# A change to a kernel

A Trainium2 kernel in raw Bass. Each change is traced through the code before it is run; then its result is given, and at the end why.

## The inputs

From the reference program:

~~~python
D_MODEL = 1024
BATCH = 1
SEQ = 512
DEPTH = 2
GRID_W = 64
CTX_LEN = 256
N_MIXERS = 2
N_MLA_LAYERS = (DEPTH + 1) // 2
N_CONV_LAYERS = DEPTH // 2
MLA_HEADS = 8
QK_NOPE = 128
QK_ROPE = 64
QK_DIM = QK_NOPE + QK_ROPE
V_DIM = 128
Q_LORA = 384
KV_LORA = 256
ROPE_FREQS = QK_ROPE // 4
ROPE_THETA = 10000.0
ATTN_SCALE = QK_DIM ** -0.5
Q_BLOCK = 128
CONV_WIDTH = 3
N_EXPERTS = 16
EC_CAPACITY = 2
D_EXPERT = 1024
EPS = 1e-6
ADA_INIT = 0.5
kernel_name = "hybrid_mla_shortconv_ecmoe_dit"
_drawn_inputs = setup_inputs
def setup_inputs(seed: int = 0) -> dict:
    key = jax.random.key(seed)
    ks = jax.random.split(key, 24)
    def nrm(k, shape, scale):
        return jax.random.normal(k, shape, jnp.float32) * scale
    return {
        "x": nrm(ks[0], (BATCH, SEQ, D_MODEL), 1.0),
        "c": nrm(ks[1], (BATCH, D_MODEL), 1.0),
        "ctx": nrm(ks[2], (BATCH, CTX_LEN, D_MODEL), 1.0),
        "c_ctx": nrm(ks[3], (D_MODEL,), 1.0),
        "norm_mix": 1.0 + nrm(ks[4], (DEPTH, D_MODEL), 0.1),
        "norm_ffn": 1.0 + nrm(ks[5], (DEPTH, D_MODEL), 0.1),
        "ada_w": nrm(ks[6], (DEPTH, D_MODEL, 6 * D_MODEL), ADA_INIT * D_MODEL ** -0.5),
        "ada_b": nrm(ks[7], (DEPTH, 6 * D_MODEL), 0.01),
        "mla_w_in": nrm(ks[8], (N_MLA_LAYERS, D_MODEL, Q_LORA + KV_LORA + QK_ROPE), D_MODEL ** -0.5),
        "mla_q_norm": 1.0 + nrm(ks[9], (N_MLA_LAYERS, Q_LORA), 0.1),
        "mla_w_qb": nrm(ks[10], (N_MLA_LAYERS, Q_LORA, MLA_HEADS * QK_DIM), Q_LORA ** -0.5),
        "mla_kv_norm": 1.0 + nrm(ks[11], (N_MLA_LAYERS, KV_LORA), 0.1),
        "mla_w_kvb": nrm(ks[12], (N_MLA_LAYERS, KV_LORA, MLA_HEADS * (QK_NOPE + V_DIM)), KV_LORA ** -0.5),
        "mla_q_gain": 1.0 + nrm(ks[13], (N_MLA_LAYERS, QK_DIM), 0.1),
        "mla_k_gain": 1.0 + nrm(ks[14], (N_MLA_LAYERS, QK_DIM), 0.1),
        "mla_w_out": nrm(ks[15], (N_MLA_LAYERS, MLA_HEADS * V_DIM, D_MODEL), (MLA_HEADS * V_DIM) ** -0.5),
        "conv_w_in": nrm(ks[16], (N_CONV_LAYERS, D_MODEL, 3 * D_MODEL), D_MODEL ** -0.5),
        "conv_w": nrm(ks[17], (N_CONV_LAYERS, CONV_WIDTH, D_MODEL), CONV_WIDTH ** -0.5),
        "conv_w_out": nrm(ks[18], (N_CONV_LAYERS, D_MODEL, D_MODEL), D_MODEL ** -0.5),
        "router_w": nrm(ks[19], (DEPTH, D_MODEL, N_EXPERTS), D_MODEL ** -0.5),
        "exp_w_gate": nrm(ks[20], (DEPTH, N_EXPERTS, D_MODEL, D_EXPERT), D_MODEL ** -0.5),
        "exp_w_up": nrm(ks[21], (DEPTH, N_EXPERTS, D_MODEL, D_EXPERT), D_MODEL ** -0.5),
        "exp_w_down": nrm(ks[22], (DEPTH, N_EXPERTS, D_EXPERT, D_MODEL), D_EXPERT ** -0.5),
    }
def setup_inputs(seed=0):
    import zlib
    import numpy as np
    out = dict(_drawn_inputs(seed))
    spreads = {}
    factors = {'ctx': 4.267,
     'ada_b': 3.113,
     'mla_q_norm': 8.0,
     'mla_kv_norm': 5.673,
     'mla_q_gain': 8.0,
     'mla_k_gain': 8.0,
     'norm_ffn': 4.217}
    for name, (base, spread) in spreads.items():
        noise = np.random.default_rng([zlib.crc32(name.encode()), seed]).standard_normal(out[name].shape)
        drawn = base * np.exp(spread * noise) if base else spread * noise
        out[name] = __import__('jax').numpy.asarray(drawn.astype(out[name].dtype))
    for name, factor in factors.items():
        out[name] = (out[name] * factor).astype(out[name].dtype)
    return out
~~~

## The kernel

This version passes the check below. Parts that the changes do not touch are left out, as marked.

~~~python
from contextlib import ExitStack
import numpy as np
import concourse.bass as bass
from concourse import mybir
F32 = mybir.dt.float32
U32 = mybir.dt.uint32
ALU = mybir.AluOpType
ACT = mybir.ActivationFunctionType
AX = mybir.AxisListType
P = 128
BANK = 512
GRID_W = 64
# ... lines 13 to 15 left out
class Chain:
    def __init__(self, eng, sem):
        self.eng, self.sem, self.n = eng, sem, 0
    def link(self, ins):
        self.n = self.n + 1
        ins.then_inc(self.sem, 1)
        self.eng.wait_ge(self.sem, self.n)
def wait(eng, sem, n):
    if not (isinstance(n, int) and n <= 0):
        eng.wait_ge(sem, n)
def build(nc, x, c, ctx, c_ctx, norm_mix, norm_ffn, ada_w, ada_b, mla_w_in, mla_q_norm, mla_w_qb,
          mla_kv_norm, mla_w_kvb, mla_q_gain, mla_k_gain, mla_w_out, conv_w_in, conv_w, conv_w_out,
          router_w, exp_w_gate, exp_w_up, exp_w_down, ident_in, rope_in, tok_in, out):
    _, T, D = x.shape
    CX = ctx.shape[1]
    KEYS = CX + T
    KC = D // P
# ... lines 33 to 37 left out
    NOPE = P
    ROPE = QK - NOPE
    RF = ROPE // 4
    HEADS = mla_w_qb.shape[2] // QK
    PAIRS = HEADS // 2
    LAT = mla_w_in.shape[2]
    VD = mla_w_kvb.shape[2] // HEADS - NOPE
    E, FF = exp_w_gate.shape[1], exp_w_gate.shape[3]
    CAP = EC_CAPACITY * T // E
    SCALE = float(QK) ** -0.5
    HALF = D // 2
    SCR = KEYS // 2
# ... lines 50 to 56 stand in the diff
        def sb(name, cols, dt=F32, rows=P):
            return es.enter_context(nc.sbuf_tensor(name, [rows, cols], dt))[:, :]
        def sem(name):
            return es.enter_context(nc.semaphore(name))
        R = [sb(f"ring{n}", KC * FF) for n in range(3)]
        W = sb("work", 24576)
        PS = es.enter_context(nc.psum_tensor("ps", [P, 8, BANK], F32))
        def view(t, lo, *dims):
            n = int(np.prod(dims))
            v = t[:, lo:lo + n]
            if len(dims) == 2:
                v = v.rearrange("p (a b) -> p a b", b=dims[1])
            if len(dims) == 3:
                v = v.rearrange("p (a b c) -> p a b c", b=dims[1], c=dims[2])
            return v
# ... lines 72 to 77 left out
        cond_T = view(sb("cond_T", KC * 32), 0, KC, 32)
        eps = sb("eps", 1)
        ones = sb("ones", 1)
        ada_part = [sb(f"ada_part{n}", BANK) for n in range(2)]
        junk = W[:, 20480:20480 + D]
# ... lines 83 to 110 left out
        rows_in = view(W, 12288, NT, D)
# ... lines 112 to 114 left out
        kvtoks = [view(t, lo, NT, 2 * (NOPE + VD)) for t, lo in ((R[1], 4096), (W, 12288))]
# ... lines 116 to 121 left out
        first_ada = [view((R[0], W)[u // 2], (u % 2) * 2 * GROUP, 2, GROUP) for u in range(FIRST_LOADS)]
        w_in = view(R[2], 0, KC, LAT)
        hT = view(R[1], 0, KC, KEYS)
        junk_in = view(R[1], 6144, D)
        pT = [view(R[0], j * 3072, NT, T) for j in range(2)]
        pT_both = R[0][:, 0:6144].rearrange("p (j a b) -> p j a b", j=2, b=T)
        sqq = view(R[0], 6144, XT, QK)
        sqk = view(R[0], 6144, NT, NOPE)
        q_rot = view(R[0], 7680, XT, 2 * ROPE)
        rtmp = [R[0][:, 6912 + m * 256:7168 + m * 256] for m in range(3)] + [R[1][:, 7936:8192]]
# ... lines 132 to 140 stand in the diff
        SLOT_AT = [(W, 0), (W, SLOT), (W, 2 * SLOT), (R[1], SLOT), (R[0], 0), (R[0], SLOT), (R[1], 0), (R[2], 0), (R[2], SLOT), (W, 20480)]
        ORDER = [list(range(10)), [7, 8, 0, 1, 2, 4, 3, 6, 5, 9]]
        SLOTS = len(SLOT_AT)
        slot_rows = [view(t, lo, 4, FF) for t, lo in SLOT_AT]
        slot_cols = [view(t, lo, KC, HALF) for t, lo in SLOT_AT]
# ... lines 146 to 151 left out
        def loads_of(L, n):
# ... lines 153 to 156 left out
            return before + sum(slot_of(0, m) == sl for m in range(CHUNKS)) + (sl in CONV_SLOT.values()) + (sl in OUT_SLOT)
        def last_use(sl):
            return max(m for m in range(CHUNKS) if slot_of(0, m) == sl)
        def conv_loads(sl):
            return 1 + sum(slot_of(0, m) == sl for m in range(CHUNKS))
        hT1 = slot_cols[HT1_SLOT]
        xnc = view(W, 16384, XT, D)
# ... lines 164 to 181 left out
        def halves_of(u):
# ... lines 183 to 185 left out
            lo, hi = slice(0, KC // 2), slice(KC // 2, KC)
# ... lines 187 to 199 left out
        acc = view(W, 12288, XT, D)
        mo_tmp = view(W, 18432, HALF)
        xT = [view(t, lo, D) for t, lo in ((W, 16384), SLOT_AT[HT1_SLOT])]
        xnt = [view(t, lo + D, D) for t, lo in ((W, 16384), SLOT_AT[HT1_SLOT])]
# ... lines 204 to 210 left out
        cond_in, vec_in, misc_in = sem("cond_in"), sem("vec_in"), sem("misc_in")
        rows_in_s = [sem("ctx_in"), sem("x_in")]
        win_in, whead_in = [sem("win_in0"), sem("win_in1")], sem("whead_in")
        mixw_in = [sem("mla_out_in")]
        xres_in = sem("xres_in")
        half_in = [sem(f"half_in{n}") for n in range(3)]
        slot_in = [sem(f"slot_in{n}") for n in range(SLOTS)]
        silu_c, consts, setup_T, setup_out = (sem(n) for n in ("silu_c", "consts", "setup_T", "setup_out"))
        std_in, xn_in, inT, inT_a, inT_d = (sem(n) for n in ("std_in", "xn_in", "inT", "inT_a", "inT_d"))
        ada_in = [sem(f"ada_in{u}") for u in range(4)]
# ... lines 221 to 227 stand in the diff
            "lat_done", "lat_a", "lat_d", "lat_std", "lat_n", "latT", "latT_d", "krot_ready"))
        proj, proj_a, proj_d, sq_ready, ss_ready, std_ready, rk_ready, kn_ready, krs_ready = (sem(n) for n in (
            "proj", "proj_a", "proj_d", "sq_ready", "ss_ready", "std_ready", "rk_ready", "kn_ready", "krs_ready"))
        qg_ready, qrot_d, qrot_p, trn, trn_a, trn_d = (sem(n) for n in (
            "qg_ready", "qrot_d", "qrot_p", "trn", "trn_a", "trn_d"))
        s_done, nmax, exp_done, p_norm, pT_done, pT_a, pT_d, pv_done, oT_ready = (sem(n) for n in (
            "s_done", "nmax", "exp_done", "p_norm", "pT_done", "pT_a", "pT_d", "pv_done", "oT_ready"))
        dve_step, act_step, pool_step = sem("dve_step"), sem("act_step"), sem("pool_step")
        conv_mm, p1_copied, joined = (sem(n) for n in ("conv_mm", "p1_copied", "joined"))
        h_summed, w_summed, z_ready, x_final = (sem(n) for n in ("h_summed", "w_summed", "z_ready", "x_final"))
        out_stored, w_scaled = sem("out_stored"), sem("w_scaled")
        def layer_sems(*names):
            return [[sem(f"{n}{L}") for L in range(2)] for n in names]
        mo_done, x_new, xT_a, xT_d, part_ps, affT_sb = layer_sems("mo_done", "x_new", "xT_a", "xT_d", "part_ps", "affT_sb")
        sq, r_ok, xn_ready, xT_ps = (sem(n) for n in ("sq", "r_ok", "xn_ready", "xT_ps"))
        part_ok, lg_done, lg_neg, lg_exp, lg_aff, affT_ps = (sem(n) for n in (
            "part_ok", "lg_done", "lg_neg", "lg_exp", "lg_aff", "affT_ps"))
        xn_st0, xn_st1 = layer_sems("xn_st0_", "xn_st1_")
        cst_ps, cst_ok, slots_f, slots_T, slots_ready = (sem(n) for n in ("cst_ps", "cst_ok", "slots_f", "slots_T", "slots_ready"))
        (used, half_used, tok_ok, xs_in0, xs_in1, xs_T, xs_mod, silu_ok, hid_ok, hid_T, hidT_ok,
         y_ok, pick_ok, spread, added) = layer_sems(
            "used", "half_used", "tok_ok", "xs_in0_", "xs_in1_", "xs_T", "xs_mod",
            "silu_ok", "hid_ok", "hid_T", "hidT_ok", "y_ok", "pick_ok", "spread", "added")
        TILES = [CT + t for t in range(XT)] + list(range(CT))
# ... lines 252 to 267 stand in the diff
            lo = (q // 4) * HALF + q % 4
            return rows[:, lo:lo + HALF - 3:4]
        def nth(t, h):
# ... lines 271 to 278 left out
        def _(sp):
            sp.dma_start(rows_in[:, 0:CT, :], ctx[0].rearrange("(t p) d -> p t d", p=P)).then_inc(rows_in_s[0], 16)
            sp.dma_start(rows_in[:, CT:NT, :], x[0].rearrange("(t p) d -> p t d", p=P)).then_inc(rows_in_s[1], 16)
            for u in range(FIRST_LOADS):
                if u == FIRST_LOADS - 1:
                    sp.wait_ge(vec_in, 16 * 11)
                sp.dma_start(first_ada[u], ada_w[0, 2 * u * P:(2 * u + 2) * P, 0:GROUP].rearrange("(k p) n -> p k n", p=P)
                             ).then_inc(ada_in[u], 16)
# ... lines 287 to 289 left out
            def load_mix_bias(L):
                sp.dma_start(gate_mix, ada_b[L:L + 1, 2 * D:3 * D].to_broadcast([P, D])).then_inc(misc_in, 16)
            def load_ffn_bias(L):
                for h in range(2):
                    sp.dma_start(gate_ffn[64 * h:64 * h + 64, :],
                                  ada_b[L:L + 1, 5 * D + HALF * h:5 * D + HALF * (h + 1)].to_broadcast([64, HALF])
# ... lines 296 to 306 left out
            def load_slice(k):
                sp.dma_start(ada_slice[k % 3], ada_w[0, k * P:(k + 1) * P, 2 * D:4 * D]).then_inc(ada_in[k % 3], 16)
            sp.wait_ge(ada_main, FIRST_LOADS)
# ... lines 310 to 313 left out
            for k in range(3, KC):
                sp.wait_ge(slice_added, k - 2)
                load_slice(k)
            sp.wait_ge(lat_done, NT)
            def load_gate(L, h):
# ... lines 319 to 325 stand in the diff
                        else:
                            sp.wait_ge(slice_added, KC + m - 2)
                        sp.dma_start(part_w[m % 4].rearrange("p (l n) -> p l n", l=2),
                                     ada_w[:, m * P:(m + 1) * P, 4 * D:5 * D].rearrange("l p n -> p l n")).then_inc(ada_in[m % 4], 16)
                    sp.wait_ge(slice_added, 2 * KC - 1)
                    load_gate(0, 0)
# ... lines 332 to 350 stand in the diff
                src = w[L, n // 6][half * HALF:(half + 1) * HALF, :].rearrange("(p m) n -> p m n", m=4)
                if n in SPLIT:
                    sp.dma_start(dst[:, 0:2, :], src[:, 0:2, :]).then_inc(half_in[n - SLOTS], 16)
                    sp.wait_ge(used[L], n - SLOTS + 1)
                    sp.dma_start(dst[:, 2:4, :], src[:, 2:4, :]).then_inc(slot_in[slot_of(L, n)], 16)
                else:
                    sp.dma_start(dst, src).then_inc(slot_in[slot_of(L, n)], 16)
            def load_ring(L):
                for n in range(SLOTS, CHUNKS):
                    if n in SPLIT:
                        sp.wait_ge(half_used[L], n - SLOTS + 1)
                    else:
# ... lines 363 to 378 stand in the diff
            sp.wait_ge(mo_done[0], 2 * XT)
            load_chunk(0, 6)
            sp.wait_ge(x_new[0], 2 * XT)
            load_mix_bias(1)
            load_chunk(0, 8)
            load_ring(0)
            def load_conv(m, h):
                sl = CONV_SLOT[m, h]
                sp.dma_start(slot_cols[sl], conv_w_in[0, :, m * D + h * HALF:m * D + (h + 1) * HALF].rearrange("(k p) n -> p k n", p=P)
# ... lines 388 to 402 left out
            load_chunk(1, 0)
            sp.wait_ge(gate_added, 2 * KC)
            load_chunk(1, 1)
# ... lines 406 to 408 left out
            load_chunk(1, 5)
            sp.wait_ge(z_ready, 2 * KC // 2)
            load_ffn_bias(1)
            load_chunk(1, 9)
            sp.wait_ge(mo_done[1], nth(XT - 1, 0))
            load_chunk(1, 7)
            sp.wait_ge(mo_done[1], 2 * XT)
            load_chunk(1, 8)
# ... lines 417 to 419 left out
            load_chunk(1, 6)
# ... lines 421 to 426 left out
        def _(pe):
            mm, tr = nc.tensor.matmul, nc.tensor.transpose
            def ada_slices(bank, src, k0, first, last_k):
                for kk in range(2):
                    for g in range(4):
                        last = mm(PS[32 * g:32 * g + 32, bank, :], cond_T[:, k0 + kk, :], src[:, kk, g * BANK:(g + 1) * BANK],
                                  start=first and kk == 0, stop=last_k and kk == 1)
                return last
# ... lines 435 to 442 stand in the diff
                last.then_inc(ada_main, 1)
            def gate_sum(L, acc_w, bank):
                pe.wait_ge(gate_added, KC * (L + 1))
                for h in range(2):
                    last = mm(PS[64 * h:64 * h + 64, bank, :], ones.to_broadcast([P, 64]), acc_w[:, h * HALF:(h + 1) * HALF],
                              start=True, stop=True)
                last.then_inc(gate_mm, 1)
            def ada_collect(c):
                first = GROUPS[c][0][1]
                sums = ada_part[c % 2]
# ... lines 453 to 489 left out
            pe.wait_ge(ada_rows, 1)
# ... lines 491 to 493 left out
            def low_rank(n):
# ... lines 495 to 504 left out
                for b, lo, hi in cuts:
                    for k in range(KC):
                        if n == 0 and lo == 0:
# ... lines 508 to 510 left out
                        last = mm(PS[:, b, 0:hi - lo], hT[:, k, j * P:(j + 1) * P], w_in[:, k, lo:hi],
# ... lines 512 to 528 left out
                if n >= 1:
                    low_rank_T(n - 1)
            pe.wait_ge(latT_d, XT)
# ... lines 532 to 538 stand in the diff
                    if UNIT_AT[i + 1] <= n < UNIT_AT[i + 2]:
                        pe.wait_ge(proj_d, 5 * (i + 2))
                        pe.wait_ge(unit_added, n)
# ... lines 542 to 548 stand in the diff
                    if n >= 1:
                        pe.wait_ge(oT_ready, 2 * n - 2)
                        wait(pe, pT_a, 8 * (n - 1) + 2 * (min(s, 7) // 2))
                    wait(pe, proj_a, 5 * n + s // 2)
                else:
                    if n >= 1:
                        pe.wait_ge(unit_added, units)
                    if n == 3 and s == 0:
                        pe.wait_ge(ada_rows, 3)
                    wait(pe, proj_d, 5 * n + s // 2)
# ... lines 559 to 567 left out
            def turn(n, groups):
# ... lines 569 to 575 left out
                for g in groups:
                    if g == 0:
                        pe.wait_ge(proj_a, 5 * n + 2)
                        pe.wait_ge(proj_d, 5 * n + 2)
# ... lines 580 to 603 left out
            def pair(i):
                kv = kvtoks[i % 2]
                u = UNIT_AT[i + 1]
                ahead = i + 1 < PAIRS
                def scores(t):
                    if t == 0:
# ... lines 610 to 612 left out
                        if i == 0:
                            pe.wait_ge(unit_added, UNITS_IN[0])
# ... lines 615 to 624 left out
                def probs_T(t):
                    for n, (b, parts) in enumerate(PT_PARTS):
                        pe.wait_ge(p_norm, 8 * i + 2 * t + 1 + max(j for j, q in parts))
                        if n == 1:
                            wait(pe, pT_d, 4 * i + t)
                            pe.wait_ge(trn_d, 4 * i + (5 if t == XT - 1 and ahead else 4))
                        elif n == 2:
# ... lines 632 to 635 left out
                            elif t == 0:
                                pe.wait_ge(unit_added, UNIT_AT[PAIRS] + 2)
                            else:
                                pe.wait_ge(pT_a, 8 * i + 2 * t)
                        else:
                            wait(pe, pT_a, 8 * i + 2 * t)
                            pe.wait_ge(trn_a, 4 * i + (6 if t == XT - 1 and ahead else 4))
# ... lines 643 to 660 left out
                if ahead:
# ... lines 662 to 673 left out
                    project(i + 1, 6, u)
                    project(i + 1, 7, u)
                    project(i + 1, 8, u)
# ... lines 677 to 688 stand in the diff
                    turn(i + 1, range(3, 8))
                    if i == 2:
                        pe.wait_ge(trn_a, 4 * i + 8)
                        ada_collect(2)
                    values(1)
                else:
                    unit(u)
                    unit(u + 1)
                    scores(1)
                    probs_T(0)
# ... lines 699 to 708 stand in the diff
            project(0, 0, 0)
            project(0, 1, 0)
            low_rank_T(NT - 1)
            project(0, 2, 0)
            project(0, 3, 0)
            pe.wait_ge(latT_d, NT)
# ... lines 715 to 727 stand in the diff
                pair(i)
            def mixer_out(L):
                if L == 0:
                    pe.wait_ge(mixw_in[0], 16)
                    pe.wait_ge(unit_added, UNITS)
# ... lines 733 to 749 left out
                def rows(t, h):
# ... lines 751 to 753 left out
                    elif L == 0:
                        pe.wait_ge(pT_a, 8 * PAIRS)
                        pe.wait_ge(pT_d, XT * PAIRS)
# ... lines 757 to 789 left out
                        pe.wait_ge(affT_sb[L], t)
                    tr(PS[0:E, 7, 0:P], aff[:, t, :], ident).then_inc(affT_ps, 1)
                def tile(t):
# ... lines 793 to 798 stand in the diff
                    if t == 0:
                        fold_constant()
# ... lines 801 to 806 left out
                    rows(t, 0)
# ... lines 808 to 814 left out
                rows(1, 1)
# ... lines 816 to 820 left out
                rows(2, 0)
# ... lines 822 to 825 left out
                rows(3, 0)
# ... lines 827 to 829 left out
                rows(2, 1)
# ... lines 831 to 835 left out
                rows(3, 1)
# ... lines 837 to 840 left out
                if L == 0:
                    pe.wait_ge(pT_a, 8 * PAIRS)
# ... lines 843 to 848 stand in the diff
                    gate_sum(1, gate_mix, GATE_BANK)
                pe.wait_ge(slots_f, L + 1)
                tr(PS[:, 7, 0:E], lists[L][3], ident[0:E, 0:E])
                tr(PS[:, 7, E:2 * E], lists[L][4], ident[0:E, 0:E]).then_inc(slots_T, 1)
            def experts(L):
# ... lines 854 to 862 left out
                def halves(bank, lhsT, n0):
                    for j in range(2):
                        n = n0 + j
                        sl = slot_of(L, n)
                        for m in range(4):
# ... lines 868 to 871 left out
                            elif m == 0 or m == 2 and n in SPLIT:
# ... lines 873 to 931 left out
            def conv_product(u, q):
# ... lines 933 to 935 left out
                lo, hi, t0, t1 = slice(0, KC // 2), slice(KC // 2, KC), slice(0, T // 2), slice(T // 2, T)
# ... lines 937 to 946 left out
                for k in range(KC // 2):
                    if n == 0 and k % 2 == 0:
                        pe.wait_ge(inT_d, 8 + k + 2)
                    ins = mm(PS[:, bank_of(u, q), 0:T // 2], left[:, k, :], right[:, k, :], start=k == 0, stop=k == KC // 2 - 1)
                ins.then_inc(conv_mm, 1)
# ... lines 952 to 986 left out
        def _(act):
# ... lines 988 to 998 left out
            for lo, src in vecs:
                act.dma_start(vec_rows[lo:lo + src.shape[0], :], src).then_inc(vec_in, 16)
# ... lines 1001 to 1012 left out
            f(stat[:, 8:8 + NT], stat[:, 0:NT], ACT.Sqrt, bias=eps, scale=1.0 / D).then_inc(std_in, 1)
            act.wait_ge(ada_main, FIRST_LOADS)
            f(ada_part[0], PS[:, ADA_BANK, :], ACT.Copy).then_inc(ada_rows, 1)
# ... lines 1016 to 1041 left out
            def square_q(n, m):
                act.wait_ge(proj_a, 5 * n + 1 + m)
                act.wait_ge(proj_d, 5 * n + 1 + m)
                wait(act, ss_ready, 4 * n + m)
                f(sqq, qtok[:, 2 * m:2 * m + 2, :].rearrange("p t (h n) -> p (t h) n", h=2), ACT.Square).then_inc(sq_ready, 1)
            def square_k(n, m):
                act.wait_ge(proj_a, 5 * n + 3 + 2 * m)
                act.wait_ge(proj_d, 5 * n + 4 + m)
# ... lines 1050 to 1055 left out
            def take_T(n, g):
                act.wait_ge(trn, 8 * n + g + 1)
                if g == 0:
                    ins = f(qT[:, 0, :], PS[:, 4, :], ACT.Copy, scale=gqk)
                elif g == 2:
                    ins = f(qTr, PS[:, 4, :], ACT.Copy)
                elif g == 4:
                    ins = f(kT[:, 1, 0:BANK], PS[:, 4, :], ACT.Copy)
                else:
                    ins = f(kTr[:, 0:BANK], PS[:, 4, :], ACT.Copy)
                ins.then_inc(trn_a, 1)
            def pair(i):
                ahead = i + 1 < PAIRS
# ... lines 1069 to 1131 left out
            def router_part(L):
                def deviation(t):
# ... lines 1134 to 1136 left out
                    f(stat[:, 8 + t:9 + t], stat[:, t:t + 1], ACT.Sqrt, bias=eps, scale=1.0 / D).then_inc(sq, 1)
# ... lines 1138 to 1182 left out
            for t in range(XT):
                act.wait_ge(added[0], XT * (E - 1) + t + 1)
                own.link(f(junk, acc[:, t, :], ACT.Square, accum_out=stat[:, t:t + 1]))
                f(stat[:, 8 + t:9 + t], stat[:, t:t + 1], ACT.Sqrt, bias=eps, scale=1.0 / D).then_inc(x_final, 1)
# ... lines 1187 to 1200 left out
        def _(dve):
            v = nc.vector
            own = Chain(dve, dve_step)
            v.memset(cond_T, 0.0).then_inc(consts, 1)
# ... lines 1205 to 1212 left out
            v.tensor_copy(cond_T[:, :, 0:2], PS[:, 7, 0:2 * KC].rearrange("p (r k) -> p k r", r=2)).then_inc(setup_out, 1)
# ... lines 1214 to 1250 left out
            for g in range(1, KC, 2):
                dve.wait_ge(inT, g + 1)
                v.tensor_scalar(hT[:, g, CX:KEYS], PS[:, T_BANKS[g % 6], :], scl[0][0][:, g, 0:1], modv[0][0][:, 0, g, 0:1],
                                ALU.mult, ALU.add).then_inc(inT_d, 1)
# ... lines 1255 to 1287 left out
            def add_slice(k):
                dve.wait_ge(ada_in[k % 3], 16 * (k // 3 + 2))
                if k == 0:
                    ins = v.tensor_scalar(ada_acc, ada_slice[0], cond_T[:, 0, 0:1], None, ALU.mult)
                else:
                    dve.wait_ge(slice_added, k)
                    ins = v.scalar_tensor_tensor(out=ada_acc, in0=ada_slice[k % 3], scalar=cond_T[:, k, 0:1], in1=ada_acc,
                                                 op0=ALU.mult, op1=ALU.add)
                ins.then_inc(slice_added, 1)
# ... lines 1297 to 1309 left out
            def turn_krot():
# ... lines 1311 to 1322 left out
                own.link(v.tensor_tensor(r4[:, :, :, 1, :], tm[0], tm[1], ALU.add))
                v.tensor_copy(krot[:, CT:NT, :], kraw[:, CT:NT, :]).then_inc(krot_ready, 1)
                dve.wait_ge(krot_ready, 1)
            def take(n, s):
                dve.wait_ge(proj, 10 * n + s + 1)
                dst = qtok[:, s, :] if s < XT else kvtoks[n % 2][:, s - XT, :]
                v.tensor_copy(dst, PS[:, 7, 0:dst.shape[1]]).then_inc(proj_d, 1)
            def add_part(k, half):
                cols = slice(half * GROUP // 2, (half + 1) * GROUP // 2)
                rows = part_w[k % 4][:, cols]
                if half == 0:
                    dve.wait_ge(ada_in[k % 4], 16 * part_loads(k))
                    wait(dve, slice_added, KC + k)
                if k == 0:
                    ins = v.tensor_scalar(rows, rows, cond_T[:, 0, 0:1], None, ALU.mult)
                else:
                    ins = v.scalar_tensor_tensor(out=rows, in0=rows, scalar=cond_T[:, k, 0:1], in1=part_w[(k - 1) % 4][:, cols],
# ... lines 1340 to 1345 stand in the diff
                    dve.wait_ge(gate_in[k // 4], 16 * (L + 1))
                if k == 0:
                    ins = v.tensor_scalar(rows, rows, cond_T[:, 0, 0:1], None, ALU.mult)
                else:
                    dve.wait_ge(gate_added, KC * L + k)
                    ins = v.scalar_tensor_tensor(out=gate_mix if L == 1 and k == KC - 1 else rows, in0=rows, scalar=cond_T[:, k, 0:1],
                                                 in1=gate_w[(k - 1) // 4][:, (k - 1) % 4, :], op0=ALU.mult, op1=ALU.add)
                ins.then_inc(gate_added, 1)
            def take_gate(L, bank):
                dve.wait_ge(gate_mm, L + 1)
                v.tensor_tensor(gate_ffn, PS[:, bank, :], gate_ffn, ALU.add)
            def add_unit(n):
                c, kp = unit_of(n)
                sums = ada_part[c % 2]
                dve.wait_ge(unit_mm, n + 1)
                if kp == 0:
                    dve.wait_ge(ada_sum, c - 1)
                    ins = v.tensor_copy(sums, PS[:, UNIT_BANK[n], :])
                else:
                    dve.wait_ge(unit_added, n)
                    ins = v.tensor_tensor(sums, PS[:, UNIT_BANK[n], :], sums, ALU.add)
                ins.then_inc(unit_added, 1)
            q8 = qtok.rearrange("p t (h n) -> p (t h) n", h=2)
            qr = q8[:, :, NOPE:QK]
            def sum_q(n, m):
                dve.wait_ge(sq_ready, 4 * n + m + 1)
                v.tensor_reduce(smal[:, 12 + 4 * m:16 + 4 * m], sqq, AX.X, ALU.add).then_inc(ss_ready, 1)
# ... lines 1373 to 1383 left out
            def sum_k(n, m):
# ... lines 1385 to 1387 left out
                v.tensor_tensor(ss.rearrange("p (t h) -> p t h", h=2), ss.rearrange("p (t h) -> p t h", h=2),
                                stat[:, 32 + 3 * m:35 + 3 * m].unsqueeze(2).to_broadcast([P, 3, 2]), ALU.add).then_inc(ss_ready, 1)
            def scale(n):
# ... lines 1391 to 1393 left out
                kk = kvtoks[n % 2].rearrange("p t (h n) -> p (t h) n", h=2)[:, :, 0:NOPE]
                v.tensor_tensor(kk, kk, smal[:, 32:44].unsqueeze(2).to_broadcast([P, 2 * NT, NOPE]), ALU.mult).then_inc(kn_ready, 1)
                own.link(v.tensor_scalar(smal[:, 52:60], smal[:, 44:52], -SCALE, None, ALU.mult))
                own.link(v.tensor_scalar(smal[:, 44:52], smal[:, 44:52], SCALE, None, ALU.mult))
            def take_T(n, g):
                dve.wait_ge(trn, 8 * n + g + 1)
                if g == 1:
                    ins = v.tensor_scalar(qT[:, 1, :], PS[:, 5, :], gqk, None, ALU.mult)
                elif g == 3:
                    ins = v.tensor_copy(kT[:, 0, 0:BANK], PS[:, 5, :])
                elif g == 5:
                    ins = v.tensor_copy(kT[:, :, BANK:KEYS], PS[:, 5, :].rearrange("p (a b) -> p a b", a=2))
                else:
                    ins = v.tensor_copy(kTr[:, BANK:KEYS], PS[:, 5, 0:KEYS - BANK])
                ins.then_inc(trn_d, 1)
            def pair(i):
                u = UNIT_AT[i + 1]
                ahead = i + 1 < PAIRS
# ... lines 1412 to 1421 left out
                def take_pT(t):
                    dve.wait_ge(pT_done, 12 * i + 3 * t + 2)
# ... lines 1424 to 1429 stand in the diff
                            add_part(k, 1)
                    if i == 2 and t < 3:
# ... lines 1432 to 1437 left out
                    if ahead and t == 0:
                        take(i + 1, 0)
                    if not ahead and t == 0:
# ... lines 1441 to 1445 left out
                    if ahead and t == 0:
                        sum_q(i + 1, 0)
                    if ahead and t == 1:
                        take(i + 1, 2)
                        sum_q(i + 1, 1)
                    if ahead and t == 2:
                        take(i + 1, 4)
# ... lines 1453 to 1460 stand in the diff
                    take(i + 1, 8)
                    if i == 1:
                        dve.wait_ge(ada_main, FIRST_LOADS + 2)
                        v.tensor_copy(ada_part[0], PS[:, 7, :]).then_inc(ada_rows, 1)
                    if UNITS_IN[i + 1]:
# ... lines 1466 to 1472 left out
                if ahead:
# ... lines 1474 to 1484 left out
            dve.wait_ge(ada_main, FIRST_LOADS + 1)
            v.tensor_copy(ada_part[1], PS[:, ADA_BANK, :]).then_inc(ada_rows, 1)
# ... lines 1487 to 1489 left out
            ada_take(1)
            take(0, 8)
# ... lines 1492 to 1498 stand in the diff
            for i in range(PAIRS):
                pair(i)
            def router_part(L):
# ... lines 1502 to 1507 left out
                def add_mix(t, h):
                    cols = slice(h * HALF, (h + 1) * HALF)
# ... lines 1510 to 1516 left out
                    v.tensor_tensor(row, prod, row, ALU.add).then_inc(x_new[L], 1)
# ... lines 1518 to 1520 left out
                def take_xT(t):
                    dve.wait_ge(xT_ps, 2 * XT * L + nth(t, 1))
                    v.tensor_copy(xT[L][:, HALF:D], PS[:, 5, :]).then_inc(xT_d[L], 1)
# ... lines 1524 to 1558 left out
                    weigh(t)
                    take_gates(t)
                add_mix(0, 0)
# ... lines 1562 to 1567 stand in the diff
                chain(0)
                add_mix(1, 1)
                take_xT(1)
# ... lines 1571 to 1592 left out
                rev = slice(CAP - 1, None, -1)
# ... lines 1594 to 1620 left out
            def experts(L):
# ... lines 1622 to 1639 left out
                def add_rows(e, r):
                    dve.wait_ge(spread[L], 2 * e + r + 1)
                    for t in (2 * r, 2 * r + 1):
                        row = acc[:, t, :].rearrange("p (a b) -> p a b", a=2)
                        b = 4 + 2 * (t % 2)
                        v.tensor_tensor(row, PS[:, b:b + 2, :], row, ALU.add).then_inc(added[L], 1)
# ... lines 1646 to 1663 left out
            def add_last(L, t):
# ... lines 1665 to 1667 left out
                v.tensor_tensor(row, PS[:, b:b + 2, :], row, ALU.add).then_inc(added[L], 1)
# ... lines 1669 to 1674 left out
            def take_conv(half):
                for g in range(KC // 2):
                    dve.wait_ge(inT, 12 + 4 * half + g // 2 + 1)
                    v.tensor_scalar(hT1[:, g, half * T // 2:(half + 1) * T // 2],
                                    PS[:, 4 * half + g // 2, (g % 2) * T // 2:(g % 2 + 1) * T // 2],
                                    scl[1][0][:, g, 0:1], modv[1][0][:, 0, g, 0:1], ALU.mult, ALU.add).then_inc(inT_d, 1)
# ... lines 1681 to 1691 left out
            def row_sums():
                T1, T2, T4 = h_sums
                lo, hi, t0, t1 = slice(0, KC // 2), slice(KC // 2, KC), slice(0, T // 2), slice(T // 2, T)
                dve.wait_ge(inT_d, 16)
                v.tensor_tensor(T1, hT1[:, lo, t1], hT1[:, lo, t0], ALU.subtract).then_inc(h_summed, 1)
# ... lines 1697 to 1699 left out
                v.tensor_tensor(hT1[:, lo, t1], hT1[:, hi, t1], hT1[:, lo, t1], ALU.subtract).then_inc(h_summed, 1)
# ... lines 1701 to 1709 left out
            def join(u):
                m, (a, b) = PART[u % 3], tiles_of(u)
                t0, t1 = slice(0, T // 2), slice(T // 2, T)
                rows = [u_pad[:, n, 1:T + 1] if m == 2 else c_sb[:, n, :] for n in range(2)]
                prod = {q: PS[:, bank_of(u, q), 0:T // 2] for q in LATE}
                def c11():
                    dve.wait_ge(conv_mm, product_no(u, "P2"))
                    dve.wait_ge(p1_copied, u + 1)
                    v.tensor_tensor(rows[0][:, t0], prod["P2"], p1_sb[:, u % 2, :], ALU.add).then_inc(joined, 1)
# ... lines 1719 to 1722 left out
                v.tensor_tensor(u2_sb, prod["P6"], p1_sb[:, u % 2, :], ALU.add).then_inc(joined, 1)
# ... lines 1724 to 1727 left out
                v.tensor_tensor(u3_sb, prod["P7"], u2_sb, ALU.add).then_inc(joined, 1)
                dve.wait_ge(conv_mm, product_no(u, "P5"))
                dve.wait_ge(joined, join_no(u, "U3"))
                v.tensor_tensor(rows[1][:, t1], prod["P5"], u3_sb, ALU.add).then_inc(joined, 1)
                v.tensor_tensor(u4_sb, prod["P5"], u2_sb, ALU.add).then_inc(joined, 1)
# ... lines 1733 to 1737 left out
                v.tensor_tensor(rows[1][:, t0], prod["P4"], u3_sb, ALU.add).then_inc(joined, 1)
# ... lines 1739 to 1746 left out
                v.tensor_tensor(rows[0][:, t1], prod["P3"], u4_sb, ALU.add).then_inc(joined, 1)
# ... lines 1748 to 1782 left out
        def _(pool):
# ... lines 1784 to 1786 left out
            def pair(i):
# ... lines 1788 to 1794 left out
                g.tensor_tensor(o5[:, :, :, 1, :], t8[0], t8[1], ALU.add).then_inc(qrot_p, 1)
# ... lines 1796 to 1821 left out
            pool.wait_ge(ada_out, len(GROUPS))
# ... lines 1823 to 1854 left out
~~~

## The check

Each version is built for the chip and then run in the instruction-level simulator with its race detector on. The run must end, and the outputs must be finite and agree with the reference within bounds. A version can fail by a data race, a semaphore race, a deadlock, NaN or inf, wrong values, a read of memory that it has not written, or a refusal by the build. The simulator fills memory that was never written with NaN and refuses most reads of bytes that still belong to an earlier tile.

## Change 1, to the kernel above

~~~diff
--- before.py
+++ after.py
@@ -50,7 +50,7 @@
     GROUP = 4 * BANK
     FIRST_LOADS = 4
     GROUPS = [((0, 0), (0, 1)), ((0, 2), (0, 3)), ((0, 4), (1, 4)), ((1, 0), (1, 1)), ((1, 2), (1, 3))]
-    UNITS = (len(GROUPS) - 3) * KC // 2
+    UNITS = 6
     assert VD == P and D == FF == 2 * BANK and T == BANK and CAP * 2 == P and D == KC * P and LAT == QL + KVL + ROPE
     es = ExitStack()
     with es:
@@ -132,9 +132,10 @@
         oT = view(R[1], 0, HEADS, T)
         kr_s = view(R[1], 7168, NT, 2 * ROPE)
         mla_out = [view(R[2], h * KC * BANK, KC, BANK) for h in range(2)]
-        ada_buf = [view(R[2], h * 2 * GROUP, 2, GROUP) for h in range(2)]
+        ada_buf = [view(t, lo, 2, GROUP) for t, lo in ((R[2], 0), (R[2], 2 * GROUP), (R[1], 0))]
         ada_acc = R[0][:, 0:GROUP]
         ada_slice = [R[0][:, m * GROUP:(m + 1) * GROUP] for m in (1, 2, 3)]
+        late_w = [view(W, n * GROUP, GROUP) for n in range(4)]
         part_w = [view(R[2], n * GROUP, GROUP) for n in range(4)]
         gate_w = [view(R[2], h * 4 * D, 4, D) for h in range(2)]
         SLOT = 4 * FF
@@ -221,7 +222,7 @@
         unit_mm, unit_added, out_half_in = (sem(n) for n in ("unit_mm", "unit_added", "out_half_in"))
         slice_added = sem("slice_added")
         gate_in, gate_added, gate_mm = [sem("gate_in0"), sem("gate_in1")], sem("gate_added"), sem("gate_mm")
-        unit_in = [sem("unit_in0"), sem("unit_in1")]
+        unit_in = [sem("unit_in0"), sem("unit_in1"), ada_in[3]]
         ada_main, ada_rows, ada_sum, ada_out, mod_ready = (sem(n) for n in (
             "ada_main", "ada_rows", "ada_sum", "ada_out", "mod_ready"))
         lat_done, lat_a, lat_d, lat_std, lat_n, latT, latT_d, krot_ready = (sem(n) for n in (
@@ -252,16 +253,18 @@
         T_BANKS = [0, 1, 3, 6, 4, 5]
         ADA_BANK = 2
         LAT_BANKS = [4, 2]
-        UNITS_IN = [2, 0, 0, 1, 5]
+        UNITS_IN = [3, 0, 0, 0, 3]
         UNIT_AT = [sum(UNITS_IN[:n]) for n in range(len(UNITS_IN))]
-        GATE_AT = UNITS_IN[0]
-        UNIT_BANK = [2, 0, 7] + [7, 6, 7, 7, 7]
+        UNIT_BANK = [2, 0, 1, 7, 6, 7]
+        UNIT_BUF = [0, 1, 2, 0, 1, 1]
         PT_PARTS = [(4, [(0, 0), (0, 1), (0, 2), (0, 3)]), (5, [(0, 4), (0, 5), (1, 4), (1, 5)]),
                     (6, [(1, 0), (1, 1), (1, 2), (1, 3)])]
         assert sum(UNITS_IN) == UNITS == len(UNIT_BANK)
         PART_AT = {(0, 0): 0, (0, 1): 1, (0, 2): 2, (1, 0): 6, (1, 1): 7}
         def part_loads(k):
-            return (4, 4, 3, 1)[k % 4] + k // 4 + 1
+            return (4, 4, 3, 3)[k % 4] + k // 4 + 1
+        def unit_loads(n):
+            return 32 * sum(UNIT_BUF[m] == UNIT_BUF[n] for m in range(n + 1)) + 16 * (UNIT_BUF[n] == 2)
         def unit_of(n):
             return 3 + n // (KC // 2), n % (KC // 2)
         def quarter(rows, q):
@@ -319,7 +322,7 @@
                 sp.dma_start(gate_w[h], ada_w[L, 4 * h * P:4 * (h + 1) * P, 5 * D:6 * D].rearrange("(k p) n -> p k n", p=P)
                              ).then_inc(gate_in[h], 16)
             for n in range(UNITS):
-                if n == GATE_AT:
+                if n == 3:
                     for m in range(KC):
                         if m < 4:
                             sp.wait_ge(unit_mm, m // 2 + 1)
@@ -332,19 +335,19 @@
                     sp.wait_ge(ada_main, FIRST_LOADS + 2)
                     load_gate(0, 1)
                     sp.wait_ge(gate_added, 5)
-                elif n == GATE_AT + 1:
+                elif n == 4:
                     sp.wait_ge(gate_mm, 1)
-                elif n >= 2:
-                    sp.wait_ge(unit_mm, n - 1)
+                elif n == 5:
+                    sp.wait_ge(unit_mm, n)
                 c, kp = unit_of(n)
                 (L, lo), (other, _) = GROUPS[c]
                 for kk in range(2):
-                    rows, buf = slice((2 * kp + kk) * P, (2 * kp + kk + 1) * P), ada_buf[n % 2][:, kk, :]
+                    rows, buf = slice((2 * kp + kk) * P, (2 * kp + kk + 1) * P), ada_buf[UNIT_BUF[n]][:, kk, :]
                     if L == other:
-                        sp.dma_start(buf, ada_w[L, rows, lo * D:lo * D + GROUP]).then_inc(unit_in[n % 2], 16)
+                        sp.dma_start(buf, ada_w[L, rows, lo * D:lo * D + GROUP]).then_inc(unit_in[UNIT_BUF[n]], 16)
                     else:
                         sp.dma_start(buf.rearrange("p (l n) -> p l n", l=2), ada_w[:, rows, lo * D:(lo + 1) * D].rearrange("l p n -> p l n")
-                                     ).then_inc(unit_in[n % 2], 16)
+                                     ).then_inc(unit_in[UNIT_BUF[n]], 16)
             def load_chunk(L, n):
                 w, half = (exp_w_gate, exp_w_up, exp_w_down)[n % 6 // 2], n % 2
                 dst = slot_rows[slot_of(L, n)]
@@ -363,16 +366,19 @@
                         sp.wait_ge(used[L], n - SLOTS + 1)
                     load_chunk(L, n)
             sp.wait_ge(proj, 10 * PAIRS)
-            load_chunk(0, 0)
-            load_chunk(0, 1)
+            for m in range(4):
+                sp.dma_start(late_w[m], ada_w[1, (4 + m) * P:(5 + m) * P, 2 * D:4 * D]).then_inc(ada_in[m], 16)
             for h, done in ((0, mixw_in[0]), (1, out_half_in)):
-                sp.wait_ge(unit_mm, UNITS - 1 + h)
+                sp.wait_ge(unit_mm, (4, 6)[h])
                 sp.dma_start(mla_out[h], mla_w_out[0, :, h * BANK:(h + 1) * BANK].rearrange("(k p) n -> p k n", p=P)
                              ).then_inc(done, 16)
             sp.wait_ge(pv_done, HEADS)
             sp.dma_start(acc, x[0].rearrange("(t p) d -> p t d", p=P)).then_inc(xres_in, 16)
             sp.wait_ge(krs_ready, PAIRS)
-            for n in (2, 3, 4, 5, 9):
+            for n in (2, 3, 4, 5):
+                load_chunk(0, n)
+            sp.wait_ge(ada_main, FIRST_LOADS + 3)
+            for n in (0, 1, 9):
                 load_chunk(0, n)
             sp.wait_ge(mo_done[0], nth(XT - 1, 0))
             load_chunk(0, 7)
@@ -435,8 +441,8 @@
             def ada_product(u):
                 pe.wait_ge(ada_in[u], 16)
                 ada_slices(ADA_BANK, first_ada[u], 2 * u, u == 0, u == FIRST_LOADS - 1).then_inc(ada_main, 1)
-            def slices_sum(c, acc_w, bank):
-                pe.wait_ge(slice_added, c * KC)
+            def slices_sum(slices, acc_w, bank):
+                pe.wait_ge(slice_added, slices)
                 for g in range(4):
                     last = mm(PS[32 * g:32 * g + 32, bank, :], ones.to_broadcast([P, 32]), acc_w[:, g * BANK:(g + 1) * BANK],
                               start=True, stop=True)
@@ -532,7 +538,7 @@
             pe.wait_ge(whead_in, 32)
             pe.wait_ge(ada_out, 1)
             def unit(n):
-                pe.wait_ge(unit_in[n % 2], 32 * (n // 2 + 1))
+                pe.wait_ge(unit_in[UNIT_BUF[n]], unit_loads(n))
                 if n == 1:
                     pe.wait_ge(ada_out, 2)
                 for i in range(PAIRS - 1):
@@ -542,7 +548,7 @@
                 if n >= UNIT_AT[PAIRS]:
                     pe.wait_ge(oT_ready, 2 * PAIRS - 2)
                     pe.wait_ge(unit_added, n - 1 if n == UNIT_AT[PAIRS] + 1 else n)
-                ada_slices(UNIT_BANK[n], ada_buf[n % 2], 2 * unit_of(n)[1], True, True).then_inc(unit_mm, 1)
+                ada_slices(UNIT_BANK[n], ada_buf[UNIT_BUF[n]], 2 * unit_of(n)[1], True, True).then_inc(unit_mm, 1)
             def project(n, s, units):
                 b = 7 - s % 2
                 if s % 2:
@@ -677,12 +683,12 @@
                     project(i + 1, 9, u)
                     if i == 1:
                         pe.wait_ge(proj_d, 5 * (i + 2))
-                        slices_sum(2, part_w[3], 7)
+                        slices_sum(2 * KC, part_w[3], 7)
                     if UNITS_IN[i + 1]:
                         unit(u)
                     turn(i + 1, range(0, 3))
                     if i == 2:
-                        pe.wait_ge(unit_added, u + 1)
+                        pe.wait_ge(proj_d, 5 * (i + 2))
                         gate_sum(0, gate_w[1][:, 3, :], 7)
                     values(0)
                     probs_T(3)
@@ -699,10 +705,8 @@
                     unit(u + 2)
                     scores(2)
                     probs_T(1)
-                    unit(u + 3)
                     scores(3)
                     probs_T(2)
-                    unit(u + 4)
                     values(0)
                     probs_T(3)
                     values(1)
@@ -715,13 +719,13 @@
             for s in range(4, 8):
                 project(0, s, 0)
                 if s == 5:
-                    slices_sum(1, ada_acc, ADA_BANK)
+                    slices_sum(KC, ada_acc, ADA_BANK)
             pe.wait_ge(ada_rows, 2)
             ada_collect(1)
             project(0, 8, 0)
             project(0, 9, 0)
             turn(0, range(0, 3))
-            for n in range(2):
+            for n in range(UNITS_IN[0]):
                 unit(n)
             turn(0, range(3, 8))
             for i in range(PAIRS):
@@ -793,6 +797,9 @@
                     product(t, 0, range(0, 4))
                     if t == 0:
                         constant()
+                        if L == 0:
+                            pe.wait_ge(unit_added, UNITS)
+                            slices_sum(2 * KC + 4, late_w[3], 7)
                     else:
                         rows(t - 1, 1)
                     product(t, 0, range(4, 8))
@@ -843,6 +850,7 @@
                     pe.wait_ge(pT_d, XT * PAIRS)
                     pe.wait_ge(unit_added, UNITS)
                     pe.wait_ge(sq, XT)
+                    pe.wait_ge(ada_rows, 4)
                     ada_collect(PAIRS - 1)
                     ada_collect(PAIRS)
                 else:
@@ -1340,6 +1348,15 @@
                                                  op0=ALU.mult, op1=ALU.add)
                 if half == 1:
                     ins.then_inc(slice_added, 1)
+            def add_late(m):
+                dve.wait_ge(ada_in[m], 16 * (part_loads(4 + m) + 1))
+                if m == 0:
+                    ins = v.tensor_scalar(late_w[0], late_w[0], cond_T[:, 4, 0:1], None, ALU.mult)
+                else:
+                    dve.wait_ge(slice_added, 2 * KC + m)
+                    ins = v.scalar_tensor_tensor(out=late_w[m], in0=late_w[m], scalar=cond_T[:, 4 + m, 0:1], in1=late_w[m - 1],
+                                                 op0=ALU.mult, op1=ALU.add)
+                ins.then_inc(slice_added, 1)
             def add_gate(L, k):
                 rows = gate_w[k // 4][:, k % 4, :]
                 if k % 4 == 0:
@@ -1424,6 +1441,8 @@
                     v.tensor_copy(pT_both[:, :, 4:6, t * P:(t + 1) * P],
                                   PS[:, 5, :].rearrange("p (j a b) -> p j a b", j=2, a=2)).then_inc(pT_d, 1)
                 for t in range(XT):
+                    if i == PAIRS - 1 and t == 0:
+                        add_late(0)
                     if i == 1 and t == 0:
                         for k in (3, 4, 5):
                             add_part(k, 0)
@@ -1453,8 +1472,10 @@
                         turn_q(i + 1)
                     if (i, t) in PART_AT:
                         add_part(PART_AT[i, t], 1)
-                    if not ahead:
+                    if not ahead and t < 2:
                         add_unit(u + t + 1)
+                    if not ahead and t < 3:
+                        add_late(t + 1)
                 if ahead:
                     take(i + 1, 6)
                     sum_k(i + 1, 0)
@@ -1492,7 +1513,7 @@
             take_T(0, 1)
             sum_k(0, 1)
             scale(0)
-            for n in range(2):
+            for n in range(UNITS_IN[0]):
                 add_unit(n)
             for g in (3, 5, 7):
                 take_T(0, g)
@@ -1562,6 +1583,9 @@
                 dve.wait_ge(cst_ps, 2 * L + 2)
                 v.tensor_copy(lg_const, PS[:, 6, 2 * P + E:2 * P + 2 * E]).then_inc(cst_ok, 1)
                 add_mix(0, 1)
+                if L == 0:
+                    dve.wait_ge(ada_main, FIRST_LOADS + 3)
+                    v.tensor_tensor(ada_part[0], PS[:, 7, :], ada_part[0], ALU.add).then_inc(ada_rows, 1)
                 take_xT(0)
                 root(0)
                 add_mix(1, 0)
~~~

### Trace

1. The hunks, in order.
 - `UNITS` goes from 8 to 6.
 - `ada_buf` gains a third buffer at R[1] columns 0..4095. `late_w` is added at W columns 0..8191.
 - `unit_in[2]` is `ada_in[3]`.
 - `UNITS_IN` becomes [3,0,0,0,3], with a new `UNIT_BANK`, `UNIT_BUF` and `unit_loads`. `part_loads` residue 3 goes from 1 to 3.
 - SP: the part and gate block moves to n == 3. The reuse waits change, late slices are loaded, `mla_out` waits are renumbered, and chunks 0 and 1 move later.
 - PE: `slices_sum` takes a slice count. `unit` uses the new buffers. Units 6 and 7 go. `gate_sum` waits on `proj_d`. A late sum goes to bank 7, and `ada_rows` 4 is awaited.
 - DVE: `add_late` is added, the unit additions change, and bank 7 is added into `ada_part[0]`.

2. Is every slice of group 4 still covered? Unit n maps to `3 + n // 4, n % 4`. Units 0..3 are group 3, and units 4 and 5 are group 4 with k = 0..3. The late loads take rows `(4 + m) * P`, m = 0..3, of layer 1, columns 2D..4D. That is k = 4..7, so coverage is complete.

3. Does the buffer at R[1] clash with `hT` (columns 0..6143) or `oT` (0..4095)? SP passes `sp.wait_ge(lat_done, NT)` before any unit load, after the low-rank products that read `hT`. `oT` comes from PV products that PE issues after unit 2 in pair 0. The Trainium skill's tensor engine page says matmuls complete in program order, so unit 2 has read its buffer by then. The storage is sound.

4. Do the totals on the `ada_in` semaphores add up?
 - Index 0: the first load, slices 0, 3, 6, then part 0 give 5 loads, or 80; `part_loads(0)` = 5. Part 4 gives 96, and late 0 gives 112 = 16 * (6 + 1).
 - Index 2: the first load, slices 2 and 5, then part 2 give 64. Part 6 gives 80 and late 2 gives 96 = 16 * (5 + 1).
 - Index 3: the first load gives 16, unit 2 adds two loads for 48, part 3 gives 64, part 7 gives 80, late 3 gives 96.
 - `unit_loads(2)` = 32 + 16 = 48, and `part_loads(3)` = 4, or 64.
 The sums agree, which leaves the ordering of the increments.

5. Can PE's wait for 48 on `ada_in[3]` be met by anything other than unit 2's two loads?
 - SP issues unit 2's loads, n = 2, without a reuse wait; each adds 16 to `ada_in[3]`.
 - At n == 3 the block runs `if m < 4: sp.wait_ge(unit_mm, m // 2 + 1)`. For m = 3 that is `unit_mm` >= 2, which units 0 and 1 supply.
 - SP then issues the `part_w[3]` load with `.then_inc(ada_in[m % 4], 16)`, on the same semaphore.
 - PE runs `for n in range(UNITS_IN[0]): unit(n)`. Unit 1 raises `unit_mm` to 2, and only afterwards does unit 2 wait `pe.wait_ge(unit_in[UNIT_BUF[n]], unit_loads(n))`, which is 48.
 Hence the part 3 load may be in flight while PE is still waiting for unit 2's loads. No line between those loads and part 3 waits for `ada_in[3]` = 48 or `unit_mm` = 3.

6. Does the shared SP queue close this? Unit 2's loads are issued first, but the skill's DMA page says completion is not FIFO per issuing engine and that two DMAs in flight sharing one semaphore can satisfy a threshold early, advising one semaphore per in-flight slot. Starting at 16, the wait needs 32 more, while up to 48 can arrive from three DMAs. For instance, 16 from one unit load, 8 from the other and 8 from part 3 make 48. PE could then read unfinished bytes of R[1]. The wait therefore accepts increments from a different transfer.

7. Did the earlier arrangement share this hazard? `ada_in[3]` had only the first load before part 3, and `sp.wait_ge(ada_main, FIRST_LOADS)` ordered that load's consumption before the slices. `unit_in` 0 and 1 now also stay safe: unit 3's load follows the gate block, unit 4's follows `gate_mm` 1, and unit 5's follows `unit_mm` 5. Only the third buffer's semaphore is affected.

8. Could a late load blur the wait of part 7 in the same way? Late loads follow `proj` >= 40. The projections of pair 3 depend on DVE takes issued after `add_part(7, ...)` in pair 1, so part 7's wait has passed.

9. Is there a cycle in pair 3? `add_late(0)` needs SP to get past `unit_mm` 5, i.e. units 3 and 4. Unit 4 waits for `unit_added` 3, already supplied by units 0..2. SP can load it after `gate_mm` 1. Unit 5 waits for `unit_added` 5; `add_unit(4)` ends DVE's t = 0. `probs_T(0)` comes before unit 5, so no cycle shows. Lines 1441 to 1445, where unit 3's addition would sit, are left out.

10. Late data: W 0..8191 held chunks 0 and 1 from the same `proj` trigger before, and those now wait for `ada_main` 7, after the late sum is read. `mla_out` waits of 4 and 6 follow units 3 and 5. `unit_added` 6 puts the bank 7 sum after unit 5 was taken. Whether `tile(0)` uses bank 7 anywhere else stands partly in left-out lines.

11. The `ada_part[0]` update is followed by `ada_rows` 4, which PE awaits before collecting. The operands, PSUM plus SBUF on VectorE, are legal.

12. The fault that the printed lines support is step 5: unit 2 and part 3 share `ada_in[3]` with nothing ordering part 3's increments after PE's wait for 48. It arises early, before pair 0 finishes. A typical timing may still deliver the data in time, but a race detector should object to the semaphore first. The forecast is a semaphore race.

Verdict before the run: it fails with a semaphore race (chance of passing: 14 in 100).

### Result

The version failed with a semaphore race.

~~~text
SemaphoreRace: SP (I-102) increments semaphore 135:ada_in3 from 48 to 64 and is not ordered after PE (I-889)'s wait for it >= 48, which can be met by SP (I-93) (incremented it to 32), SP (I-94) (incremented it to 48) and also by SP (I-94) (incremented it to 48) and this update: on hardware the wait may pass after either.
~~~

## Trying a fix

Steps 5 and 6 found this fault: PE (I-889) is unit 2's wait for 48, SP (I-93) and (I-94) are its loads, and SP (I-102) is part 3's load, 48 to 64. Part 3 must follow unit 2's wait, which `unit_mm` 3 proves without another semaphore.

~~~diff
--- before.py
+++ after.py
@@ -326,5 +326,5 @@
                     for m in range(KC):
                         if m < 4:
-                            sp.wait_ge(unit_mm, m // 2 + 1)
+                            sp.wait_ge(unit_mm, (1, 1, 2, 3)[m])
                         else:
                             sp.wait_ge(slice_added, KC + m - 2)
~~~

PE raises `unit_mm` to 3 only after unit 2's wait, so part 3's increment is ordered behind it; totals and buffers stay as they are. Unit 2 precedes pair 0 and its printed waits need no part load, so no cycle shows. Later loads on `ada_in` follow their predecessors' waits. The remaining risk is a fault hidden behind the first, in left-out lines: DVE's taking of the gate sum or the users of banks 1 and 7. Chance of passing: 77 in 100.

The patched version passed the check.

The pass confirms that ordering part 3 behind unit 2's wait clears the race in the simulator; the patched version was not run on a chip. The patch cures the fault. The words "Part 3 must follow unit 2's wait" are too strict: a wait of SP for `ada_in[3]` at 48 before it issues part 3 would order the increment after the ones that unit 2 counts, which is also safe (not run). The patch gives up the chance of issuing part 3 before unit 2's product.

## Why change 1 failed

An increment that a wait did not count is safe when it is ordered after that wait or after the increments that the wait counted; part 3's was ordered after neither. Before the change `ada_in[3]` had one load before the parts, and `sp.wait_ge(ada_main, FIRST_LOADS)` put its use first.

A chip could be harmed (not run), by the early filling that step 6 takes from the Trainium skill's DMA page.

The trace in hindsight. The forecast was right, by the true cause; steps 5 and 6 decided it. Step 4's totals and step 6's 16 + 16 + 8 + 8 = 48 recount correctly.

Step 9 is false in one detail: "`add_unit(4)` ends DVE's t = 0". `add_late(1)` follows it in that trip, since `if not ahead and t < 3:` stands after. This starts no cycle: SP issues all four late loads together, with no wait between them. Step 9's place for unit 3's addition and step 10's bank 7 rest partly on left-out lines. The patched version's pass, with only one wait changed, shows that neither gave a fault in this check. No second fault was named.

To carry over. When a new buffer's loads are counted on an existing semaphore, find the next DMA that increments it and check that its issue waits either for the consumer to have passed its own wait or for all the loads which that wait counts to have made their increments; a guard on the destination buffer alone need not supply that order.
